# A change to a kernel

A Trainium2 kernel in Tile. Each change is traced through the code before it is run; then its result is given, and at the end why.

## The inputs

From the reference program:

~~~python
D_MODEL = 1024
BATCH = 1
SEQ = 1024
DEPTH = 2
HEAD_DIM = 64
N_HEADS_A = 8
N_HEADS_B = 8
N_KV_HEADS_B = 2
DILATED_BRANCHES = ((128, 1), (512, 4), (2048, 16))
WINDOW_B = 128
REL_BUCKETS = 32
REL_MAX_DIST = 1024
N_REL_HEADS = N_HEADS_A + N_HEADS_B
D_ATTN_IN = (3 * N_HEADS_A + N_HEADS_B + 2 * N_KV_HEADS_B) * HEAD_DIM
D_ATTN_OUT = (N_HEADS_A + N_HEADS_B) * HEAD_DIM
RWKV_HEAD = 64
RWKV_HEADS = D_MODEL // RWKV_HEAD
DECAY_LORA = 64
AAA_LORA = 64
GATE_LORA = 128
D_FF = 4 * D_MODEL
N_ATTN_LAYERS = (DEPTH + 1) // 2
N_RWKV_LAYERS = DEPTH // 2
NORM_EPS = 1e-6
GN_EPS = 64e-5
NEG_INF = -1e30
kernel_name = 'hybrid_dilated_swa_rwkv7_encoder'
F32 = jnp.float32
_drawn_inputs = setup_inputs
def setup_inputs(seed: int = 0) -> dict:
    key = jax.random.key(seed)
    ks = iter(jax.random.split(key, 40))
    def nrm(shape, scale):
        return scale * jax.random.normal(next(ks), shape, F32)
    NA, NR, D = N_ATTN_LAYERS, N_RWKV_LAYERS, D_MODEL
    return {
        'x': nrm((BATCH, SEQ, D), 1.0),
        'rel_table': nrm((REL_BUCKETS, N_REL_HEADS), 0.5),
        'norm_g': 1.0 + nrm((DEPTH, 4, D), 0.05),
        'attn_w_in': nrm((NA, D, D_ATTN_IN), D ** -0.5),
        'attn_sink': nrm((NA, N_HEADS_B), 0.5),
        'attn_w_out': nrm((NA, D_ATTN_OUT, D), D_ATTN_OUT ** -0.5),
        'rk_mu_prev': jax.random.uniform(next(ks), (NR, 6, D), F32, 0.0, 0.5),
        'rk_mu_next': jax.random.uniform(next(ks), (NR, 6, D), F32, 0.0, 0.5),
        'rk_w_r': nrm((NR, D, D), D ** -0.5),
        'rk_w_k': nrm((NR, D, D), D ** -0.5),
        'rk_w_v': nrm((NR, D, D), D ** -0.5),
        'rk_w_o': nrm((NR, D, D), D ** -0.5),
        'rk_k_k': 0.85 + nrm((NR, D), 0.05),
        'rk_k_a': 1.0 + nrm((NR, D), 0.05),
        'rk_r_k': nrm((NR, RWKV_HEADS, RWKV_HEAD), 0.1),
        'rk_gn_w': 1.0 + nrm((NR, D), 0.05),
        'rk_gn_b': nrm((NR, D), 0.02),
        'rk_w0': -2.0 + nrm((NR, 2, D), 1.0),
        'rk_w1': nrm((NR, 2, D, DECAY_LORA), D ** -0.5),
        'rk_w2': nrm((NR, 2, DECAY_LORA, D), 0.1 * DECAY_LORA ** -0.5),
        'rk_a0': nrm((NR, 2, D), 0.5),
        'rk_a1': nrm((NR, 2, D, AAA_LORA), D ** -0.5),
        'rk_a2': nrm((NR, 2, AAA_LORA, D), 0.5 * AAA_LORA ** -0.5),
        'rk_g1': nrm((NR, 2, D, GATE_LORA), D ** -0.5),
        'rk_g2': nrm((NR, 2, GATE_LORA, D), GATE_LORA ** -0.5),
        'mlp_w1': nrm((DEPTH, D, D_FF), D ** -0.5),
        'mlp_w2': nrm((DEPTH, D_FF, D), D_FF ** -0.5),
    }
def setup_inputs(seed=0):
    import zlib
    import numpy as np
    out = dict(_drawn_inputs(seed))
    spreads = {}
    factors = {'attn_sink': 8.0, 'rk_gn_b': 5.948, 'rk_w1': 5.927, 'rk_w2': 6.125}
    for name, (base, spread) in spreads.items():
        noise = np.random.default_rng([zlib.crc32(name.encode()), seed]).standard_normal(out[name].shape)
        drawn = base * np.exp(spread * noise) if base else spread * noise
        out[name] = __import__('jax').numpy.asarray(drawn.astype(out[name].dtype))
    for name, factor in factors.items():
        out[name] = (out[name] * factor).astype(out[name].dtype)
    return out
~~~

## The kernel

This version passes the check below. Parts that the changes do not touch are left out, as marked.

~~~python
import numpy as np
from contextlib import ExitStack
import concourse.bass as bass
import concourse.tile as tile
from concourse import mybir
F32 = mybir.dt.float32
F32R = mybir.dt.float32r
AF = mybir.ActivationFunctionType
ALU = mybir.AluOpType
AX = mybir.AxisListType
PSUM = bass.MemoryType.PSUM
DRAM = bass.MemoryType.DRAM
P = 128
T = 1024
# ... lines 15 to 20 left out
def fsl(i, n):
    return slice(i * n, (i + 1) * n)
class Ctx:
    pass
def setup_consts(tc, ctx, ap):
    nc = tc.nc
    g = Ctx()
    cp = ctx.enter_context(tc.tile_pool(name="consts", bufs=1))
    g.ident = cp.tile([P, P], F32, name="ident")
    nc.sync.dma_start(out=g.ident, in_=ap["c_ident"])
# ... lines 31 to 42 left out
def norm_feed(tc, g, es, grow, put, bank=None):
    nc = tc.nc
    sp = es.enter_context(tc.tile_pool(name="nf", bufs=2, side="right"))
    if bank is None:
        pp = es.enter_context(tc.tile_pool(name="nfp", bufs=2, space=PSUM, side="right"))
        bank = lambda: pp.tile([P, 512], F32, tag="pt", name="pt")
    grow_t = sp.tile([P, D], F32, name="ngrow", bufs=1)
    nc.gpsimd.dma_start(out=grow_t, in_=grow.partition_broadcast(P))
    def feed(tt, h):
# ... lines 52 to 55 left out
        nc.vector.scalar_tensor_tensor(out=un, in0=h, scalar=r, in1=grow_t, op0=ALU.mult, op1=ALU.mult)
        for hf in range(2):
            ps = bank().rearrange("p (k t) -> p k t", t=P)
            for k4 in range(4):
                nc.tensor.transpose(ps[:, k4, :], un[:, fsl(4 * hf + k4, P)], g.ident)
            put(tt, fsl(hf, 4), ps)
    return feed
def split_u(tc, es, es_f, g, grow):
# ... lines 64 to 67 left out
    def put(tt, kts, ps):
        o = (slice(None), kts, fsl(tt, P))
        nc.scalar.activation(uhi[o], ps, AF.Copy)
# ... lines 71 to 76 left out
def split_w(nc, raw, hi, lo):
    nc.scalar.activation(hi, raw, AF.Copy)
# ... lines 79 to 86 left out
def factor(nc, term, blocks, x_tile, hi, lo, add, sub):
# ... lines 88 to 90 left out
        add.tensor_tensor(out=y, in0=x, in1=blocks[term[2]], op=ALU.add if term[1] == "+" else ALU.subtract)
        x = y
    nc.scalar.activation(hi, x, AF.Copy)
    sub.tensor_tensor(out=lo, in0=x, in1=hi, op=ALU.subtract)
def mlp_u(tc, g, es_t, es_u, es_f, grow):
# ... lines 96 to 101 left out
    def put(tt, kts, ps):
        nc.scalar.activation(u[:, kts, fsl(tt, P)], ps, AF.Copy)
        if tt < 4 and kts.start == 0:
            hi, lo = (t[:, :, fsl(tt, P)] for t in r.t[2])
            nc.scalar.activation(hi, ps, AF.Copy)
# ... lines 107 to 126 left out
def mlp(tc, g, es_t, es_u, mu, mj, h_dram, w1, w2, grow, tail):
    nc = tc.nc
    NP = FF // P // 2
    dve, pool = nc.vector, nc.gpsimd
    with ExitStack() as es:
        dp = es.enter_context(tc.tile_pool(name="m_hd", bufs=1, space=DRAM))
        hd = [dp.tile([P, 2, T], F32, name=f"hd{p}") for p in range(NP)]
        pw = es.enter_context(tc.tile_pool(name="m_w3", bufs=1))
        p1 = es.enter_context(tc.tile_pool(name="m_p1", bufs=1))
        ps = [es.enter_context(tc.tile_pool(name=f"m_ps{i}", bufs=n, space=PSUM, side=s))
              for i, (n, s) in enumerate(((6, "left"), (2, "right")))]
# ... lines 138 to 145 left out
        hp, w2s = {}, {}
        HTAG = (2, 3, 0, 1, 4, 5, 2, 3, 0, 1, 4, 5, 0, 2, 3, 2)
        def load2(s):
            if s < NP and s not in w2s:
# ... lines 150 to 152 left out
                if s >= 4:
                    hp[s] = p2t(f"h{HTAG[s]}")
                    nc.sync.dma_start(out=hp[s], in_=hd[p])
# ... lines 156 to 167 left out
        hs, ch = {}, {}
        def run1(p, m, w):
            c = ch.setdefault(p, {})
# ... lines 171 to 175 left out
            if m in (2, 5):
                c[m] = p1.tile([P, 512], F32, tag=f"q{m}", name="q", bufs=2)
                nc.scalar.activation(c[m], bank, AF.Copy)
# ... lines 179 to 201 left out
            if m == 6 and p < NP - 4:
                nc.sync.dma_start(out=hd[p], in_=hs[p])
# ... lines 204 to 232 left out
        hp.update({s: hs[order[s]] for s in range(4)})
# ... lines 234 to 239 left out
        def prep2(s, m, c):
            ab = [hp[s][:, f, fsl(t, 512)] for t in range(2) for f in range(2)]
# ... lines 242 to 251 left out
        def take(m):
            for i, sign in Seven.TO[m]:
                for j in range(4):
                    a = acc[i][:, j]
                    if i not in begun:
                        nc.scalar.activation(a, banks[j], AF.Copy)
# ... lines 258 to 281 left out
        for s in range(cuts[-1], NP):
# ... lines 283 to 294 left out
            for h in range(2):
                for f in range(2):
                    for x, (hi, lo), e in ((w2s, t[1], pool), (hp, t[0], dve)):
                        x, hi, lo = x[s][:, f, fsl(h, 512)], hi[f][h], lo[f][h]
                        nc.scalar.activation(hi, x, AF.Copy)
# ... lines 300 to 303 left out
        bk = {}
        def product(tt):
            bk[tt] = [pm() for _ in range(2)]
            n, o = tt // 4, fsl(tt % 4, P)
            for i, (a, b) in enumerate(fac):
                for f in range(2):
                    for h in range(2):
                        mm3(nc, bk[tt][h], a[0][f][n][:, o], a[1][f][n][:, o], b[0][f][h], b[1][f][h],
                            i + f == 0, i == len(fac) - 1 and f == 1)
        st = {}
        def sums(tt):
# ... lines 315 to 322 left out
            for h in range(2):
                dve.tensor_tensor(out=y[h], in0=y[h], in1=bk[tt][h], op=ALU.add)
# ... lines 325 to 327 left out
        def residual(tt):
            hr, sq, y, r = st[tt]
            for h in range(2):
                o = fsl(h, 512)
                dve.scalar_tensor_tensor(out=sq[:, o], in0=y[h], scalar=r, in1=grow_t[:, o], op0=ALU.mult, op1=ALU.mult)
# ... lines 333 to 347 left out
def bias_tables(tc, es, ap, bd_a, bd_b):
    nc = tc.nc
    sp = es.enter_context(tc.tile_pool(name="bt", bufs=1))
    pp = es.enter_context(tc.tile_pool(name="btp", bufs=2, space=PSUM))
    dp = es.enter_context(tc.tile_pool(name="btd", bufs=1, space=DRAM))
    row = dp.tile([16, NA + WB], F32, name="bd_r")
# ... lines 354 to 362 left out
        ps = pp.tile([P, 512], F32, tag="ps", name="ps")
# ... lines 364 to 370 left out
def skew(bd, h, off, pitch, rows, cols):
    base = bd[h]
    return bass.AP(base.tensor, base.offset + off + rows - 1, [[pitch - 1, rows], [1, cols]])
def attention(tc, g, ap, ocd):
    nc = tc.nc
    with ExitStack() as es:
        dp = es.enter_context(tc.tile_pool(name="a_d", bufs=1, space=DRAM))
# ... lines 378 to 402 left out
                    ps = pp.tile([P, 512], F32, tag="ps", name="ps")
# ... lines 404 to 410 left out
        cp = es.enter_context(tc.tile_pool(name="a_c", bufs=2))
# ... lines 412 to 414 left out
        sp = es.enter_context(tc.tile_pool(name="a_s", bufs=5))
# ... lines 416 to 430 left out
        def make_q(widx):
            qs = [qp.tile([P, T], F32R, tag=f"q{j}", name=f"q{j}") for j in range(2)]
            for half, ps in project(widx):
                for j in range(2):
                    a, b = fsl(j, HD), fsl(1 - j, HD)
                    o = qs[j][:, fsl(half, 512)]
                    nc.scalar.activation(o[a], ps[a], AF.Copy, scale=-0.125)
                    nc.vector.scalar_tensor_tensor(out=o[b], in0=ps[a], scalar=-0.125, in1=o[a],
                                                   op0=ALU.mult, op1=ALU.subtract)
            return qs
        def make_k(widx):
            ks = [qp.tile([P, T], F32R, tag=f"k{j}", name=f"k{j}") for j in range(2)]
            kl = [qp.tile([P, T], F32R, tag=f"kl{j}", name=f"kl{j}") for j in range(2)]
            for half, ps in project(widx):
                hs = fsl(half, 512)
                for j in range(2):
                    a, b = fsl(j, HD), fsl(1 - j, HD)
                    nc.scalar.activation(ks[j][a, hs], ps[a], AF.Copy)
                    nc.vector.tensor_tensor(out=kl[j][a, hs], in0=ps[a], in1=ks[j][a, hs], op=ALU.subtract)
                    nc.scalar.activation(ks[j][b, hs], ps[a], AF.Copy)
# ... lines 451 to 454 left out
        def banded(tiles, q, k, bias, vtile, vcols, mneg, sink=None, W=256):
            po = None
            for i, (qsl, ksl, blocks, boff) in enumerate(tiles):
# ... lines 458 to 463 left out
                s = sp.tile([P, W], F32, tag="S", name="S")
                nc.vector.tensor_tensor_reduce(out=s[:, :n], in0=ps[:, :n], in1=bias[:, boff:boff + n], scale=1.0,
                                               scalar=BIGNEG, op0=ALU.add, op1=ALU.min, accum_out=mneg[:, i:i + 1])
                if sink is not None:
# ... lines 468 to 472 left out
                for b in range(nb):
                    nc.tensor.transpose(pt[:, fsl(b, P)], s[:, fsl(b, P)], g.ident)
                nc.scalar.activation(st[:, :n], pt[:, :n], AF.Copy)
# ... lines 476 to 482 left out
        def normalise(po, j, n, out, dall):
# ... lines 484 to 487 left out
            nc.vector.tensor_tensor(out=out, in0=po[:, :n, o0:o0 + HD],
                                    in1=rec[:, :n].unsqueeze(2).to_broadcast([P, n, HD]), op=ALU.mult)
        t1 = []
        for tt in range(TT):
            k0 = min(max(0, P * tt - 64), T - 256)
            bl = (7, 8) if tt == 0 else (9, 10) if tt == TT - 1 else (tt - 1, tt)
            t1.append(((P * tt, P, 1), (k0, 256, 1), bl, k0 - P * tt + P))
        t2 = [((512 * hf + r, P, 4), (r, 256, 4), (2 * r, 2 * r + 1), P * (1 - hf)) for hf in range(2) for r in range(4)]
        t3 = [((r, P, 8), (r, P, 8), (r,), 0) for r in range(8)]
        for pr in range(4):
# ... lines 498 to 517 left out
            for j in range(2):
# ... lines 519 to 527 left out
                for tiles, bias, vt, o in ((t1, b1, v1, o1), (t2, b2, v2, o2), (t3, b3, v3, o3)):
# ... lines 529 to 554 left out
            os_ = [o[:, :, :128].rearrange("p t (h c) -> p t h c", h=2) for o in (o1, n2, n3)]
            for w, o in zip(ws, os_):
                nc.vector.tensor_tensor(out=w, in0=w, in1=sm, op=ALU.mult)
            for i in range(3):
                e = nc.vector if i == 0 else nc.gpsimd
                for j in range(2):
                    e.tensor_tensor(out=os_[i][:, :, j], in0=os_[i][:, :, j],
                                    in1=ws[i][:, :, j].unsqueeze(2).to_broadcast([P, TT, HD]), op=ALU.mult)
# ... lines 563 to 573 left out
        nc.vector.tensor_scalar(out=nsk, in0=sk, scalar1=-1.0, scalar2=None, op0=ALU.mult)
# ... lines 575 to 579 left out
        for pr in range(4):
# ... lines 581 to 584 left out
            for j in range(2):
# ... lines 586 to 591 left out
                for i0, po in banded(tb, qs[j], kb[kv], bb, vb, vcols, mneg, nsk[:, h:h + 1], 384):
# ... lines 593 to 597 left out
                    nc.vector.tensor_tensor(out=oc[:, sl, fsl(j, HD)], in0=po[:, :, o0:o0 + HD],
                                            in1=dall[:, sl].unsqueeze(2).to_broadcast([P, 4, HD]), op=ALU.mult)
            nc.sync.dma_start(out=ocd[4 + pr], in_=oc)
def mix_out(tc, g, layer, o_tile, w_dram, h_in, natural, sink):
    nc = tc.nc
    with ExitStack() as es:
# ... lines 604 to 619 left out
        def split(tt, hf):
# ... lines 621 to 623 left out
            if natural:
                src = pp.tile([P, 4, P], F32, tag="t", name="t")
                for k4 in range(4):
                    nc.tensor.transpose(src[:, k4, :], oc[:, 4 * hf + k4, :], g.ident)
            nc.scalar.activation(oh[:, ks], src, AF.Copy)
# ... lines 629 to 649 left out
        for tt in range(TT):
# ... lines 651 to 663 left out
            if tt < lead:
                y, junk = junk, [ins[tt][0][:, fsl(i, 4)] for i in range(2)]
                for i in range(2):
                    nc.scalar.activation(y[i], banks[tt][i], AF.Copy)
# ... lines 668 to 671 left out
            for i in range(2):
                o = fsl(i, 512)
                nc.vector.scalar_tensor_tensor(out=sq[:, o], in0=y[i], scalar=r, in1=grow_t[:, o], op0=ALU.mult,
                                               op1=ALU.mult)
                nc.vector.tensor_tensor(out=hr[:, o], in0=hr[:, o], in1=sq[:, o], op=ALU.add)
            sink(tt, hr)
RC = 64
HC = 8
HT = RC * HC
XP = 2 * (65 + 2 * RC)
# ... lines 682 to 684 left out
def rwkv_u(tc, g, es, ap):
# ... lines 686 to 695 left out
    nc.gpsimd.tensor_scalar(out=r.c0, in0=r.c0, scalar1=-1.0, scalar2=1.0, op0=ALU.mult, op1=ALU.add)
    def put(tt, kts, ps):
        nc.scalar.activation(u[:, kts, 1 + tt * P:1 + tt * P + P], ps, AF.Copy)
    r.put = put
    return r
def rwkv_proj(tc, g, ap, ru, dr):
    nc = tc.nc
    with ExitStack() as es:
        u, mu, c0 = ru.u, ru.mu, ru.c0
        def pool(name, bufs, side="right", st=es, space=None):
            kw = {"space": space} if space else {"side": side}
            return st.enter_context(tc.tile_pool(name=name, bufs=bufs, reuse_waits="tile", **kw))
        pc = pool("r_c", 1)
# ... lines 709 to 717 left out
        par = pc.tile([P, 9, KT], F32, name="par")
        nc.sync.dma_start(out=par, in_=ap["rk_par"])
        KK_, KA_, RK_ = 0, 1, 2
        oka = pc.tile([P, KT], F32, name="oka")
        nc.gpsimd.tensor_scalar(out=oka, in0=par[:, KA_], scalar1=-1.0, scalar2=1.0, op0=ALU.mult, op1=ALU.add)
        blk = pc.tile([P, P], F32, name="blk")
# ... lines 724 to 726 left out
        sg = [pc.tile([P, 2, T], F32R, name=f"sg{d}") for d in range(2)]
        def c64(x):
            return x.rearrange("p (c t) -> p c t", t=RC)
        def mix(c, kt, half, p, tag, bufs):
            at = lambda k: u[:, kt, half * 512 + k:half * 512 + 512 + k]
            x = psd.get("x", p0).tile([P, 512], F32, tag="x", name="x")
            nc.scalar.activation(x, at(1), AF.Copy, scale=c0[:, c, kt:kt + 1])
            for i in range(2):
                nc.vector.scalar_tensor_tensor(out=x, in0=at(2 * i), scalar=mu[:, i, c, kt:kt + 1], in1=x,
                                               op0=ALU.mult, op1=ALU.add)
            xh = p.tile([P, 512], F32R, tag=tag + "h", name=tag + "h", bufs=bufs)
            xl = p.tile([P, 512], F32R, tag=tag + "l", name=tag + "l", bufs=bufs)
            nc.scalar.activation(xh, x, AF.Copy)
            nc.vector.tensor_tensor(out=xl, in0=x, in1=xh, op=ALU.subtract)
            return xh, xl
        def stream(x_of, w, cols, tags, done):
            n = (cols.stop - cols.start) // P
            banks = [psd.get(t, pp).tile([P, 512], F32, tag=t, name="mm") for t in tags]
            for kt in range(KT):
                xh, xl = x_of(kt)
                wr = pw.tile([P, 512], F32, tag="wr", name="wr")[:, :n * P]
                nc.sync.dma_start(out=wr, in_=w[kt, :, cols])
                whi = pw.tile([P, 512], F32R, tag="wh", name="wh")[:, :n * P]
                wlo = pw.tile([P, 512], F32R, tag="wl", name="wl")[:, :n * P]
                nc.scalar.activation(whi, wr, AF.Copy)
# ... lines 752 to 759 left out
        def together(*streams):
            while next(streams[0], streams) is not streams:
# ... lines 762 to 775 left out
        def r_done(half):
            def done(pr, ps):
                o = po.tile([P, 512], F32, tag="o", name="o")
                nc.scalar.activation(o, ps, AF.Copy)
# ... lines 780 to 782 left out
        def k_done(half):
            def done(pr, ps):
                ks[pr, half] = pa.tile([P, 512], F32, tag="k", name="k", bufs=8)
                nc.scalar.activation(ks[pr, half], ps, AF.Copy)
            return done
        def v_done(half):
            def done(pr, ps):
# ... lines 790 to 792 left out
                nc.scalar.activation(o, ps, AF.Copy)
                nc.sync.dma_start(out=quad(dr.v, pr, half), in_=o)
                nc.gpsimd.tensor_tensor(out=y, in0=y, in1=o, op=ALU.mult)
                nc.sync.dma_start(out=quad(dr.y, pr, half), in_=y)
            return done
        def hidden(c, i, half):
            tgt = (tw, ta)[i]
            hs = fsl(half, 512)
            def done(_, ps):
                th = ph.tile([P, 512], F32, tag="th", name="th")
                nc.scalar.activation(th, ps, AF.Tanh if i == 0 else AF.Copy)
# ... lines 804 to 829 left out
        class Side:
# ... lines 831 to 840 left out
            def step(self):
                self.run = [x for x in self.run if next(x, 0) is None]
                for x in (self.new.pop(0) if self.new else ()):
                    if next(x, 0) is None:
                        self.run.append(x)
                return bool(self.new or self.run)
            def norm(self, nh, pr):
# ... lines 848 to 858 left out
                for c in range(4):
                    for h in range(2):
                        nc.tensor.matmul(ps[fsl(h, 64), fsl(c, P)], lhsT=rs[:, c, h:h + 1].to_broadcast([P, 64]), rhs=g.ident,
                                         start=True, stop=True)
                nc.vector.scalar_tensor_tensor(out=kk, in0=ks[pr, nh], scalar=par[:, KK_, pr:pr + 1], in1=ps,
                                               op0=ALU.mult, op1=ALU.mult)
                nc.sync.dma_start(out=quad(dr.rk, pr, nh)[:, 1], in_=kk)
            def unit(self, w, nh, pr, d):
# ... lines 867 to 877 left out
                a = pa.tile([P, HC, RC], F32, tag="a", name="a", bufs=2)
                nc.gpsimd.memset(cs[:, :, 0:1], 0.0)
                for i, (hid, o) in enumerate(((tw, rev(cs[:, :, 1:65])), (ta, rev(a)))):
# ... lines 881 to 883 left out
                    dr.last.append(nc.scalar.activation(o, c64(ps), AF.Sigmoid, bias=par[:, 5 + 2 * i + d, pr:pr + 1]))
                yield
                an = pa.tile([P, HC, RC], F32, tag="an", name="an", bufs=2)
                flat = cs.rearrange("p c t -> p (c t)")
                nc.vector.tensor_tensor_scan(out=flat, data0=m65, data1=flat, initial=0.0, op0=ALU.mult, op1=ALU.add)
                nc.vector.scalar_tensor_tensor(out=an, in0=a, scalar=-1.0, in1=rev(c64(kk)), op0=ALU.mult, op1=ALU.mult)
                nc.vector.tensor_scalar(out=a, in0=a, scalar1=par[:, KA_, pr:pr + 1], scalar2=oka[:, pr:pr + 1],
                                        op0=ALU.mult, op1=ALU.add)
                nc.gpsimd.tensor_tensor(out=a, in0=a, in1=rev(c64(k)), op=ALU.mult)
# ... lines 893 to 902 left out
                nc.scalar.activation(o, ps, AF.Copy)
                nc.sync.dma_start(out=quad(dr.g[d], pr, nh), in_=o)
                yield
                kr = pa.tile([P, 512], F32, tag="kr", name="kr", bufs=2)
                nc.vector.scalar_tensor_tensor(out=c64(kr), in0=rev(a), scalar=par[:, RK_, pr:pr + 1], in1=c64(w.r),
                                               op0=ALU.mult, op1=ALU.mult)
                ps = sm("s1")
                sd.last = nc.tensor.matmul(ps, lhsT=blk, rhs=kr, start=True, stop=True).ins
                yield
                if d == 0:
                    w.y = pa.tile([P, 512], F32, tag="y", name="y")
                nc.vector.tensor_tensor(out=w.y if d == 0 else kr, in0=ps, in1=o, op=ALU.mult)
                if d == 1:
                    nc.gpsimd.tensor_tensor(out=w.y, in0=w.y, in1=kr, op=ALU.add)
                    nc.sync.dma_start(out=quad(yb, pr, nh), in_=w.y)
        yb = dr.yb
        with ExitStack() as es_h:
            ph = pool("r_h", 2, "left", es_h)
            psd.update({n: pool(f"r_p{n}", b, st=es_h, space=PSUM) for n, b in (("s0", 1), ("s1", 1), ("x", 2))})
            for half in range(2):
                together(main(0, 0, half, 0, r_done(half)), gate_hidden(5, half))
                together(main(0, 0, half, 1, r_done(half)), hidden(1, 0, half), hidden(4, 1, half))
            del psd["x"]
        with ExitStack() as es_a:
            pa = pool("r_a", 2, "left", es_a)
            psd.update({n: pool(f"r_p{n}a", c, st=es_a, space=PSUM) for n, c in (("s0", 3), ("s1", 1))})
            sd = Side()
            def beside(main, n):
                acc = 0
                while True:
                    with (tc.issue_after(sd.last) if sd.last is not None else ExitStack()):
                        if next(main, 0) is not None:
                            return
                    acc += n
                    while acc >= 1:
                        sd.step()
                        acc -= 1
            pace = (1, 1, 1, 1.5)
            for half in range(2):
                for part in range(2):
                    beside(main(2, 1, half, part, k_done(half)), pace[2 * half + part - 1])
                    sd.part(half, range(4 * part, 4 * part + 4))
            beside(main(3, 2, 0, 0, v_done(0)), pace[3])
            while sd.step():
                pass
        for half, part in ((0, 1), (1, 0), (1, 1)):
            for _ in main(3, 2, half, part, v_done(half)):
                pass
def rwkv_scan(tc, g, ap, dr, yd):
    nc = tc.nc
    NS = T // P
    NX = 4 * (65 + 2 * RC)
    with ExitStack() as es:
        def pool(name, bufs, side="right", space=None):
            kw = {"space": space} if space else {"side": side}
            return es.enter_context(tc.tile_pool(name=name, bufs=bufs, reuse_waits="tile", **kw))
        NQ = 9
        sl = {}
        def slots(side, *ns):
            for n in ns:
                sl[n] = pool(f"s_q{n}", 1, side)
        slots("right", 3, 4)
        t2 = pool("s_2", 2)
        hp = pool("s_h", 3)
        lp = pool("s_l", 1)
        slots("right", 5, 6, 7)
        cp = pool("s_c", 1, "left")
        t1 = pool("s_1", 1, "left")
        te = pool("s_e", 2, "left")
        ip = pool("s_i", 1, "left")
        slots("left", 0, 1, 2, 8)
        psC = pool("s_pc", 1, space=PSUM)
        psA = pool("s_pa", 2, space=PSUM)
        psB = pool("s_pb", 1, space=PSUM)
        consts = {}
        for n in ("ones64", "center", "amask"):
            consts[n] = cp.tile([P, P], F32, name=n)
            nc.sync.dma_start(out=consts[n], in_=ap["c_" + n])
        par = cp.tile([P, 2, KT], F32, name="par")
        nc.sync.dma_start(out=par, in_=ap["rk_par"][:, 3:5])
        GW_, GB_ = 0, 1
# ... lines 984 to 996 stand in the diff
            return psB.tile([P, 512], F32, tag="B", name="B", bufs=1)
        def psl():
            return psB.tile([P, 512], F32, tag="L", name="L", bufs=1)
        def c64(x):
            return x.rearrange("p (c t) -> p c t", t=RC)
        def tokens(d, e, n):
            return slice(e * P, (e + n) * P) if d == 0 else slice((NS - e - n) * P, (NS - e) * P)
        def ordered(x, d):
            return (x if d == 0 else x[:, :, ::-1]).rearrange("p q (c t) -> p q c t", t=RC)
        def quad(x):
            return x.rearrange("p (q c) t -> p q c t", q=2)
        class Batch:
            def __init__(self, b):
                self.b, self.m, self.half = b, b // 2, b % 2
                self.slots = [Ctx() for _ in range(4)]
                self.xt = [None, None]
                self.nd = dp.tile([2, 32, 64, 64], F32, tag="nd", name="nd")
                self.xd = dp.tile([3, 2, 32, 32, 32], F32, tag="xd", name="xd")
        def prep(q, i):
            e = 4 * q.half + i
            w = q.slots[i]
            sp = sl[(4 * q.b + i) % NQ]
            w.af = sp.tile([P, 2, 4, 2, P], F32, tag="af", name="af")
            w.zr, w.bn = ([sp.tile([P, 4, 2, RC], F32, tag=f"{n}{d}", name=f"{n}{d}") for d in range(2)] for n in ("zr", "bn"))
            w.pc = [sp.tile([P, 4], F32, tag=f"pc{d}", name=f"pc{d}") for d in range(2)]
            for d in range(2):
                x = te.tile([P, NX], F32, tag="x", name="x")
                nc.sync.dma_start(out=x, in_=dr.x[d][q.m][:, e, :])
                rk = te.tile([P, 2, 2, P], F32, tag="rk", name="rk")
                nc.sync.dma_start(out=rk, in_=dr.rk[q.m][:, :, :, tokens(d, e, 1)])
# ... lines 1027 to 1033 stand in the diff
                zr = w.zr[d]
                nc.vector.tensor_tensor(out=quad(zr[:, :, 0]), in0=quad(cs[:, :, 0:64]), in1=ordered(rk[:, :, 1], d),
# ... lines 1036 to 1063 stand in the diff
                        nc.sync.dma_start(out=q.nd[j, fsl(i, 8)].transpose([1, 0, 2]),
                                          in_=afv[fsl(1 - j, 64), :, j, 0:64])
                yield
        def invert(q):
            nb = ip.tile([P, 32, 32], F32, tag="nb", name="nb")
            for i in range(2):
                nc.sync.dma_start(out=nb[fsl(i, 64)], in_=q.nd.rearrange("j u s t -> (j u) s t")[:, fsl(i, 32), fsl(i, 32)])
            tmp = ip.tile([P, 512], F32, tag="xtmp", name="xtmp")
            for t in range(30, 0, -1):
                n = 31 - t
                tv = tmp[:, :t * n].rearrange("p (a b) -> p a b", b=n)
                nc.vector.tensor_tensor(out=tv, in0=nb[:, 0:t, t:t + 1].to_broadcast([P, t, n]),
                                        in1=nb[:, t:t + 1, t + 1:32].to_broadcast([P, t, n]), op=ALU.mult)
                li = nc.vector.tensor_tensor(out=nb[:, 0:t, t + 1:32], in0=nb[:, 0:t, t + 1:32], in1=tv, op=ALU.add)
                if t % 2 == 0:
                    yield
            q.inv = li
            nc.gpsimd.memset(nb.rearrange("p s t -> p (s t)")[:, ::33], 1.0)
            nc.sync.dma_start(out=q.xd[0:2].rearrange("i j u s t -> (i j u) s t"), in_=nb)
            for th in range(2):
                xbt = ip.tile([P, 512], F32, tag="xtmp", name="xbt")[0:64].rearrange("p (t s) -> p t s", s=32)
                nc.scalar.activation(xbt, nb[0:64, :, fsl(th, 16)].transpose([0, 2, 1]), AF.Copy)
                nc.sync.dma_start(out=q.xd[2].rearrange("j u t s -> (j u) t s")[:, fsl(th, 16)], in_=xbt)
            for hf in range(2):
                xt = q.xt[hf] = ip.tile([P, 16, 32], F32, tag="xt", name="xt", bufs=2)
                for j in range(2):
                    for i in (2 * hf, 2 * hf + 1):
                        afv = q.slots[i].af.rearrange("p d c j t -> p (d c) j t")
                        for k in range(2):
                            nc.sync.dma_start(out=afv[fsl(2 - 2 * j + k, 32), :, j, fsl(k, 32)],
                                              in_=q.xd[k, j, fsl(i, 8)].transpose([1, 0, 2]))
                    nc.sync.dma_start(out=xt[fsl(2 - 2 * j, 32)], in_=q.xd[2, j, fsl(hf, 16)].transpose([1, 0, 2]))
                yield
        def post(q, i):
            e = 4 * q.half + i
            w, xt = q.slots[i], q.xt[i // 2]
            w.sv = lp.tile([P, 2, 4, 2, RC], F32, tag="sv", name="sv", bufs=3)
            sv = w.sv.rearrange("p d u j t -> p (d u) j t")
            ps = psb()
            for d in range(2):
                x = te.tile([P, 2, P], F32, tag="v", name="v")
                nc.sync.dma_start(out=x, in_=dr.v[q.m][:, :, tokens(d, e, 1)])
                if d == 1:
                    vr = te.tile([P, 2, P], F32, tag="v", name="vr")
                    nc.gpsimd.tensor_copy(vr, x[:, :, ::-1])
                    x = vr
                for u in range(4):
                    for j in range(2):
                        rows = fsl(j, 64)
                        nc.tensor.matmul(ps[rows, fsl(4 * d + u, RC)], lhsT=x[:, u // 2, fsl(u % 2, RC)],
# ... lines 1114 to 1120 stand in the diff
            psv = ps[:, 0:256].rearrange("p (u t) -> p u t", t=32)
            qs = ip.tile([P, 8, 32], F32, tag="qs", name="qs")
            for u in range(8):
                for j in range(2):
                    r1, r2 = fsl(2 - 2 * j, 32), fsl(3 - 2 * j, 32)
                    nc.tensor.matmul(psv[r2, u, :], lhsT=af[r1, u, j, 32:64], rhs=xt[r1, i % 2 * 8 + u, :], start=True,
                                     stop=True)
            for j in range(2):
                r2 = fsl(3 - 2 * j, 32)
                nc.scalar.activation(qs[r2], psv[r2], AF.Copy)
            yield
            ps = psb()
            psv = ps[:, 0:256].rearrange("p (u t) -> p u t", t=32)
            for u in range(8):
                for j in range(2):
                    r1, r2 = fsl(2 - 2 * j, 32), fsl(3 - 2 * j, 32)
                    nc.tensor.matmul(psv[r1, u, :], lhsT=qs[r2, u, :], rhs=af[r2, u, j, 32:64], start=True, stop=True)
            for j in range(2):
                r1 = fsl(2 - 2 * j, 32)
                nc.scalar.activation(af[r1, :, j, 32:64], psv[r1], AF.Copy)
            yield
        def scan(q, i, hs, side):
            w = q.slots[i]
            w.ot = t2.tile([P, 2, 2, 2, RC], F32, tag="ot", name="ot")
            for c in range(2):
                for pr in range(2):
                    for d in range(2):
                        with tc.high_priority(50):
                            ci = 2 * pr + d
                            u = 2 * pr + c
                            zr, bn, af, pc, sv = w.zr[d][:, u], w.bn[d][:, u], w.af[:, d, u], w.pc[d], w.sv[:, d, u]
# ... lines 1152 to 1172 stand in the diff
                            if not last:
# ... lines 1174 to 1189 stand in the diff
                                                 start=True, stop=h is None)
# ... lines 1191 to 1197 stand in the diff
                        side()
        def finish(q, i):
            e = 4 * q.half + i
            m = q.m
            w = q.slots[i]
            nat = [tokens(d, e, 1) for d in range(2)]
            gt = t2.tile([P, 2, 2, P], F32, tag="gt", name="gt", bufs=1)
            y = t2.tile([P, 2, 2, P], F32, tag="y", name="y", bufs=1)
            for d in range(2):
                nc.sync.dma_start(out=gt[:, d], in_=dr.g[d][m][:, :, nat[d]])
                nc.sync.dma_start(out=y[:, d], in_=(yh[m % 2] if q.half else dr.y[m])[:, :, nat[d]])
            ot = w.ot.rearrange("p d q c t -> p d q (c t)")
            sq = t2.tile([P, 2, 2, P], F32, tag="osq", name="osq", bufs=1)
            flat = sq.rearrange("p d q t -> p (d q t)")
            nc.scalar.activation(sq, ot, AF.Square)
            ps = psl()
            nc.tensor.matmul(ps, lhsT=consts["ones64"], rhs=flat, start=True, stop=True)
            yield
            nc.scalar.activation(flat, ps, AF.Ln, bias=gneps)
            nc.scalar.activation(flat, flat, AF.Exp, scale=-0.5)
            for pr in range(2):
                n = 2 * m + pr
                nc.vector.scalar_tensor_tensor(out=ot[:, :, pr], in0=ot[:, :, pr], scalar=par[:, GW_, n:n + 1],
                                               in1=sq[:, :, pr], op0=ALU.mult, op1=ALU.mult)
                nc.vector.scalar_tensor_tensor(out=gt[:, :, pr], in0=ot[:, :, pr], scalar=par[:, GB_, n:n + 1],
                                               in1=gt[:, :, pr], op0=ALU.add, op1=ALU.mult)
            nc.gpsimd.tensor_tensor(out=y, in0=y, in1=gt, op=ALU.add)
            for d in range(2):
                to = yd[2 * m:2 * m + 2, :, nat[d]].rearrange("q p t -> p q t") if q.half else yh[m % 2][:, :, nat[d]]
                nc.sync.dma_start(out=to, in_=y[:, d])
            yield
        yh = [dp.tile([P, 2, T], F32, name=f"yh{i}", bufs=1) for i in range(2)]
        class Bulk:
            def __init__(self):
                self.l = []
            def add(self, *gens):
                self.l.extend(gens)
            def step(self):
                while self.l:
                    if next(self.l[0], self) is not self:
                        return True
                    self.l.pop(0)
                return False
            def drain(self):
                while self.step():
                    pass
        def first(q):
            while q.xt[0] is None:
                next(q.gi)
                yield
        bs = [Batch(0)]
        b1, b2, b3 = Bulk(), Bulk(), Bulk()
        for i in range(4):
            b1.add(prep(bs[0], i))
        gi = invert(bs[0])
        b1.drain()
        for x in gi:
            if bs[0].xt[0] is not None:
                break
        b1.add(post(bs[0], 0))
        b1.drain()
        for G in range(4, NQ - 1):
            if G % 4 == 0:
                bs.append(Batch(G // 4))
            b1.add(prep(bs[G // 4], G % 4))
        b1.drain()
        NB = KT
        hs = None
        for G in range(4 * NB):
            b, i = G // 4, G % 4
            q = bs[b]
            if i == 0 and b % 2 == 0:
                hs = [None] * 4
            g2 = G + NQ - 1
            if G == 0:
                q.gi = gi
            if i == 1 and b + 1 < NB:
                bn = bs[b + 1]
                bn.gi = invert(bn)
                while not hasattr(bn, "inv"):
                    next(bn.gi)
# ... lines 1279 to 1287 left out
            if i == 1 and b + 1 < NB:
                b2.add(first(bn))
# ... lines 1290 to 1302 left out
def rwkv(tc, g, ap, es_u, ru, h_in, layer_out):
    with ExitStack() as es:
        dp = es.enter_context(tc.tile_pool(name="r_d", bufs=1, space=DRAM))
# ... lines 1306 to 1379 left out
def trunk(tc, ap, out):
    nc = tc.nc
    rows = lambda a: a.rearrange("(t p) d -> p t d", p=P)
    with ExitStack() as es:
        g = setup_consts(tc, es, ap)
        dp = es.enter_context(tc.tile_pool(name="resid", bufs=1, space=DRAM))
        h = [dp.tile([P, TT, D], F32, name=f"h{i}") for i in range(3)]
        ocd = dp.tile([KT, P, TT, P], F32, name="ocd")
        def layer_out(layer, o_tile, w, h_in, hd, natural, tail):
            with ExitStack() as es_m:
# ... lines 1390 to 1392 left out
                def sink(tt, t):
                    nc.sync.dma_start(out=hd[:, tt, :], in_=t)
# ... lines 1395 to 1402 left out
                mlp(tc, g, es_t, es_u, mu, mj, hd, ap["mlp_w1"][layer], ap["mlp_w2"][layer], ap["norm_g"][layer, 3], tail)
# ... lines 1404 to 1413 left out
        layer_out(0, lambda tt: ocd[:, :, tt, :].rearrange("k p c -> p k c"), ap["w_out"], rows(ap["x"]), h[0], True, tail0)
        es_f.close()
        rwkv(tc, g, ap, es_r, ru, h[1], lambda o_tile: layer_out(
            1, o_tile, ap["w_o"], h[1], h[2], False,
            lambda bank: lambda tt, t: nc.sync.dma_start(out=rows(out)[:, tt, :], in_=t)))
# ... lines 1419 to 1431 left out
~~~

## The check

Each version is built for the chip and then run in the instruction-level simulator with its race detector on. The run must end, and the outputs must be finite and agree with the reference within bounds. A version can fail by a data race, a semaphore race, a deadlock, NaN or inf, wrong values, a read of memory that it has not written, or a refusal by the build. The simulator fills memory that was never written with NaN and refuses most reads of bytes that still belong to an earlier tile. Tile gives a tile its slot at its first write; tiles of one tag take their slots in the order in which the code first writes them, while other ready work may be reordered; a deadlock over slots is found when the kernel is built. The race detector takes semaphore waits and drains, with what follows from them, as order. Queue order serves between TensorE's matmuls and transposes, except in the row-tile case below; on another engine it does not order a compute instruction's write after an earlier compute instruction's read, whatever the distance. It also counts as data races, when nothing orders them, two engines on one PSUM bank and 32-partition quadrant, reads included; two matmuls from different row tiles of one tiling mode into one bank and quadrant; and two Pool instructions in which different Q7 cores both read or both write the same 16 partitions, the cores being counted from each operand's start partition. A wait on an engine's compute instruction covers its earlier compute instructions. Most reads of SBUF or PSUM bytes last written under another tensor's name are refused, padding included.

## Change 1, to the kernel above

~~~diff
--- before.py
+++ after.py
@@ -984,13 +984,8 @@
         gneps = cp.tile([P, 1], F32, name="gneps")
         nc.vector.memset(gneps, GN_EPS)
         dp = es.enter_context(tc.tile_pool(name="s_d", bufs=2, space=DRAM))
-        hbd = [[t1.tile([P, P], F32, name=f"h{d}{i}") for i in range(2)] for d in range(4)]
-        ybd = [t1.tile([P, 2, RC], F32, name=f"y{d}") for d in range(4)]
-        for x in sum(hbd, ybd):
-            nc.gpsimd.memset(x, 0.0)
-        bk = t1.tile([P, 4, 2, 2, RC], F32, name="bk")
-        for j in range(2):
-            nc.gpsimd.memset(bk[fsl(1 - j, 64), :, j], 0.0)
+        hst = [[t1.tile([P, RC], F32, name=f"h{d}{i}") for i in range(2)] for d in range(4)]
+        yst = [t1.tile([P, RC], F32, name=f"y{d}") for d in range(4)]
         def psa():
             return psA.tile([P, 512], F32, tag="A", name="A")
         def psb():
@@ -1027,7 +1022,7 @@
                 cs = x[:, 0:4 * 65].rearrange("p (c t) -> p c t", t=65)
                 a = c64(x[:, 4 * 65:4 * (65 + RC)])
                 kd = c64(x[:, 4 * (65 + RC):])
-                ipr = te.tile([P, 4, RC], F32, tag="ipr", name="ipr", bufs=1)
+                ipr = te.tile([P, 4, RC], F32, tag="ipr", name="ipr")
                 nc.scalar.activation(ipr, cs[:, :, 1:65], AF.Exp, scale=KAPPA)
                 nc.scalar.activation(cs, cs, AF.Exp, scale=-KAPPA)
                 nc.gpsimd.tensor_copy(w.pc[d], cs[:, :, 64])
@@ -1036,28 +1031,30 @@
                                         op=ALU.mult)
                 nc.vector.tensor_tensor(out=quad(zr[:, :, 1]), in0=quad(cs[:, :, 1:65]), in1=ordered(rk[:, :, 0], d),
                                         op=ALU.mult)
+                bk = te.tile([P, 4, 3, RC], F32, tag="bk", name="bk")
+                nc.vector.tensor_tensor(out=bk[:, :, 1], in0=kd, in1=ipr, op=ALU.mult)
                 for j in range(2):
                     rows = fsl(j, 64)
-                    nc.vector.tensor_tensor(out=bk[rows, :, j, j], in0=kd[rows], in1=ipr[rows], op=ALU.mult)
-                    nc.gpsimd.tensor_tensor(out=bk[rows, :, j, 1 - j], in0=a[rows], in1=ipr[rows], op=ALU.mult)
+                    nc.gpsimd.tensor_tensor(out=bk[rows, :, 2 - 2 * j], in0=a[rows], in1=ipr[rows], op=ALU.mult)
+                pair = [bk[fsl(j, 64), :, 1 - j:3 - j].rearrange("p u a b -> p u (a b)") for j in range(2)]
                 yield
+                ps = [psa(), psa()]
+                for u in range(4):
+                    for j in range(2):
+                        nc.tensor.matmul(ps[j][:, fsl(u, P)], lhsT=pair[j][:, u],
+                                         rhs=zr[fsl(j, 64), u].rearrange("p a b -> p (a b)"), start=True, stop=True)
                 for j in range(2):
-                    ps = psa()
-                    for u in range(4):
-                        nc.tensor.matmul(ps[:, fsl(u, P)], lhsT=bk[:, u, j].rearrange("p a b -> p (a b)"),
-                                         rhs=zr[:, u].rearrange("p a b -> p (a b)"), start=True, stop=True)
                     o = w.af[:, d, :, j, :]
-                    nc.scalar.activation(o, ps.rearrange("p (u t) -> p u t", t=P), AF.Copy)
+                    nc.scalar.activation(o, ps[j].rearrange("p (u t) -> p u t", t=P), AF.Copy)
                     nc.gpsimd.tensor_tensor(out=o, in0=o, in1=consts["amask"].unsqueeze(1).to_broadcast([P, 4, P]),
                                             op=ALU.mult)
                     yield
-                for j in range(2):
-                    rows = fsl(j, 64)
-                    ps = psa()
-                    for u in range(4):
-                        nc.tensor.transpose(ps[:, fsl(u, RC)], bk[rows, u, j].rearrange("p a b -> p (a b)"),
-                                            g.ident[rows, rows])
-                    nc.scalar.activation(w.bn[d][:, :, j, :], c64(ps[:, 0:4 * RC]), AF.Copy)
+                ps = psa()
+                for u in range(4):
+                    for j in range(2):
+                        rows = fsl(j, 64)
+                        nc.tensor.transpose(ps[:, fsl(2 * u + j, RC)], pair[j][:, u], g.ident[rows, rows])
+                nc.scalar.activation(w.bn[d].rearrange("p u j t -> p (u j) t"), c64(ps), AF.Copy)
                 if d == 1:
                     afv = w.af.rearrange("p d c j t -> p (d c) j t")
                     for j in range(2):
@@ -1114,7 +1111,6 @@
                                          rhs=consts["center"][:, rows], start=True, stop=True)
             for j in range(2):
                 nc.scalar.activation(sv[fsl(j, 64), :, j, :], c64(ps[fsl(j, 64)]), AF.Copy)
-                nc.gpsimd.memset(sv[fsl(1 - j, 64), :, j, :], 0.0)
             yield
             af = w.af.rearrange("p d u j t -> p (d u) j t")
             ps = psb()
@@ -1152,21 +1148,22 @@
                             h = hs[ci]
                             ch = psC.tile([P, 512], F32, tag=f"c{ci}", name=f"c{ci}")
                             last = q.half == 1 and i == 3 and c == 1
-                            y = ybd[ci]
+                            y = yst[ci]
                             if h is not None and not last:
-                                hd = hp.tile([P, P], F32, tag=f"hd{ci}", name=f"hd{ci}", bufs=1)
+                                hd = hp.tile([P, RC], F32, tag=f"hd{ci}", name=f"hd{ci}", bufs=1)
                                 nc.scalar.activation(hd, h, AF.Copy, scale=pc[:, u:u + 1])
+                            hs_, os_ = [fsl(j, 64) for j in range(2)], [fsl(1 - j, 64) for j in range(2)]
                             for j in range(2):
-                                nc.tensor.matmul(ch[fsl(1 - j, 64), 0:64], lhsT=af[:, j, 0:64], rhs=sv[:, j, :],
+                                nc.tensor.matmul(ch[os_[j], 0:64], lhsT=af[hs_[j], j, 0:64], rhs=sv[hs_[j], j, :],
                                                  start=True, stop=h is None)
                             if h is not None:
                                 for j in range(2):
-                                    nc.tensor.matmul(ch[fsl(1 - j, 64), 0:64], lhsT=zr[:, 0, :], rhs=h[:, fsl(j, 64)],
+                                    nc.tensor.matmul(ch[os_[j], 0:64], lhsT=zr[hs_[j], 0, :], rhs=h[hs_[j], :],
                                                      start=False, stop=True)
-                            nc.scalar.activation(y[0:64, 1], ch[0:64, 0:64], AF.Copy)
-                            nc.vector.tensor_copy(y[64:128, 0], ch[64:128, 0:64])
+                            nc.scalar.activation(y[0:64], ch[0:64, 0:64], AF.Copy)
+                            nc.vector.tensor_copy(y[64:128], ch[64:128, 0:64])
                             for j in range(2):
-                                nc.tensor.matmul(ch[fsl(1 - j, 64), 64:128], lhsT=af[:, j, 0:64], rhs=y[:, j], start=True,
+                                nc.tensor.matmul(ch[os_[j], 64:128], lhsT=af[os_[j], j, 0:64], rhs=y[os_[j]], start=True,
                                                  stop=True)
                             nc.vector.tensor_copy(sv[64:128, 0, :], ch[64:128, 64:128])
                             nc.scalar.activation(sv[0:64, 1, :], ch[0:64, 64:128], AF.Copy)
@@ -1174,16 +1171,13 @@
                                 for j in range(2):
                                     nc.tensor.matmul(ch[fsl(j, 64), 128:192], lhsT=bn[:, j, :], rhs=sv[:, j, :], start=True,
                                                      stop=True)
-                                hn = hbd[ci][c]
-                                for j in range(2):
-                                    rows = cols = fsl(j, 64)
-                                    if h is None:
-                                        nc.vector.tensor_scalar(out=hn[rows, cols], in0=ch[rows, 128:192],
-                                                                scalar1=pc[rows, u:u + 1], scalar2=None, op0=ALU.mult)
-                                    else:
-                                        nc.vector.scalar_tensor_tensor(out=hn[rows, cols], in0=ch[rows, 128:192],
-                                                                       scalar=pc[rows, u:u + 1], in1=hd[rows, cols],
-                                                                       op0=ALU.mult, op1=ALU.add)
+                                hn = hst[ci][c]
+                                if h is None:
+                                    nc.vector.tensor_scalar(out=hn, in0=ch[:, 128:192], scalar1=pc[:, u:u + 1], scalar2=None,
+                                                            op0=ALU.mult)
+                                else:
+                                    nc.vector.scalar_tensor_tensor(out=hn, in0=ch[:, 128:192], scalar=pc[:, u:u + 1], in1=hd,
+                                                                   op0=ALU.mult, op1=ALU.add)
                                 hs[ci] = hn
                             for j in range(2):
                                 nc.tensor.matmul(ch[fsl(j, 64), 128:192], lhsT=sv[:, j, :], rhs=af[:, j, 64:128],
@@ -1191,7 +1185,7 @@
                             if h is not None:
                                 for j in range(2):
                                     rows = fsl(j, 64)
-                                    nc.tensor.matmul(ch[rows, 128:192], lhsT=h[:, rows], rhs=zr[:, 1, :], start=False,
+                                    nc.tensor.matmul(ch[rows, 128:192], lhsT=h[rows, :], rhs=zr[rows, 1, :], start=False,
                                                      stop=True)
                             o = w.ot[:, 0, pr, c, :] if d == 0 else w.ot[:, 1, pr, 1 - c, ::-1]
                             nc.scalar.activation(o, ch[:, 128:192], AF.Copy)
~~~

### Trace

1. The diff, hunk by hunk.
- Hunk 1: the `t1` state tiles `hbd` [128,128] and `ybd` [128,2,64] become `hst` and `yst`, both [128,64]. Their memsets go, as do the persistent `bk` and its memsets.
- Hunk 2: `ipr` loses `bufs=1` and takes the two slots of `te`.
- Hunk 3: `bk` becomes a `te` tile [128,4,3,64]. `pair[j]` is a 64-partition view of it. The `af` matmuls contract over 64 rows into two `psa()` tiles. The eight transposes go into one `psa()` tile, read by one activation.
- Hunk 4: the memset of the off-half of `sv` in `post` goes.
- Hunk 5: `hd` becomes [128,64]. The first three matmul groups in `scan` take 64-row operands and write `ch` (tags c0 to c3, one bank each).
- Hunk 6: `hn` is written by one 128-partition VectorE instruction.
- Hunk 7: the last accumulating matmul takes `h[rows, :]` and `zr[rows, 1, :]`.

2. Who writes `bk` before `pair` reads it? Slot 1 is written on all partitions by `out=bk[:, :, 1], in0=kd`. For j=0, `bk[0:64, :, 2]` gets `a*ipr`. For j=1, `bk[64:128, :, 0]` gets it. `pair[0]` is `bk[0:64, :, 1:3]`, that is [kd, a]. `pair[1]` is `bk[64:128, :, 0:2]`, that is [a, kd]. The old layout had kd at index j and a at index 1-j, which gives the same two orders. The corners never written, `bk[0:64,:,0]` and `bk[64:128,:,2]`, lie outside both views. The merge `(a b)` joins two adjacent runs of 64, so each `pair[j][:, u]` is a dense [64,128].

3. The GpSimd writes of `bk`. In each one `a[rows]`, `ipr[rows]` and the output start at the same partition, 0 or 64, as the removed line `out=bk[rows, :, j, 1 - j]` did. The j=0 write covers partitions 0 to 63 and the j=1 write covers 64 to 127, in different slots. No byte is shared between the two, and Tile tracks the readers on TensorE.

4. The `af` matmuls. `ps = [psa(), psa()]` takes both slots of tag A (`psA` has bufs 2). For u=0, j=0: lhsT starts at partition 0, K=64, output `ps[0][:, 0:128]`. For u=0, j=1: lhsT and rhs start at partition 64, output `ps[1][:, 0:128]`. For u=3 the columns are 384:512, the end of the bank. The Trainium skill, TensorE: Matmul & The Clock Gate, states that the row of the tile position comes from where the operands start in SBUF. So j=0 and j=1 are two row tiles. Each has its own live tile and therefore its own bank, which closes this place.

5. The third `psa()` needs a slot. It waits for `ps[0]` to be released, which follows the j=0 activation into `w.af`. That activation depends only on instructions written before this third `psa()`, matmuls already issued among them, so no cycle over slots forms.

6. The transposes. Before the change `ps = psa()` stood inside `for j in range(2)`, so each row half had its own tile. Now one `ps` serves both halves:
`nc.tensor.transpose(ps[:, fsl(2 * u + j, RC)], pair[j][:, u], g.ident[rows, rows])`.
- u=0, j=0: input partitions 0 to 63, `ident[0:64, 0:64]`, output partitions 0 to 127, columns 0:64.
- u=0, j=1: input partitions 64 to 127, `ident[64:128, 64:128]`, output partitions 0 to 127, columns 64:128.
- u=2, j=0 and j=1: columns 256:320 and 320:384.
- u=3, j=1: columns 448:512.
All eight fill one 2 KiB bank, and each covers all four quadrants.

7. Are consecutive transposes from different row tiles of one tiling mode? A transpose is a matmul in transpose mode. Both have 64 rows and the same shapes, one at row 0 and one at row 64. The Trainium skill, PSUM — Partial Sum Buffer, states that different row tiles may not access one bank at the same time, that software has to synchronise them, and that such writes into one bank and quadrant raise the collision error or give wrong sums.

8. Does anything order them? They are neighbours on the TensorE queue, with disjoint columns and no instruction between them. Tile gives two TensorE instructions queue order only, and the check does not accept queue order across row tiles. The j=1 transpose reads `bk[64:128]`, already waited for by the matmuls of step 4, and no wait on the j=0 transpose follows from that. The pair (u=0, j=0) and (u=0, j=1) is thus an unordered pair of writes into one bank and quadrant. It is first issued in `prep(bs[0], 0)` at d=0, and again in every `prep`. This is a data race on every schedule.

9. Operand legality there: fp32 in, fp32 out, output [128,64] from input [64,128], lhs and identity starting on the same partition. `c64(ps)` is [128,8,64] and `w.bn[d]` merged as `(u j)` is [128,8,64], with index 2u+j matching the column block. The build has nothing to refuse in these lines.

10. The removed memset of `sv`. `post` now writes only `sv[rows j, :, j, :]`. The first group reads `sv[hs_[j], j, :]`, which is exactly that half. The off-halves are written by `tensor_copy(sv[64:128, 0, :], ...)` and `activation(sv[0:64, 1, :], ...)` before the full reads `sv[:, j, :]` in the 128:192 groups. No unwritten byte is read.

11. `yst` and `hst` without memsets. `y[0:64]` and `y[64:128]` are both written from `ch` before `rhs=y[os_[j]]`. `hn` is written on all 128 partitions before `hs[ci] = hn` makes it the next `h`. On the first chunk `h is None` and nothing reads the state. `hd` [128,64] matches `h`. In `scalar_tensor_tensor`, `pc` and `hd` both start at partition 0, and only one tensor input is in PSUM.

12. Row tiles in `scan`. First group: j=0 reads rows 0 to 63 and writes `ch[64:128]`, j=1 reads rows 64 to 127 and writes `ch[0:64]`. The quadrants differ. The `zr` group keeps the same mapping, so each half accumulates from the row tile that started it. The third group uses `os_[j]` for both: rows 64 to 127 now write `ch[64:128, 64:128]`, a quadrant earlier written from rows 0 to 63. It reads `y[64:128]`, copied by VectorE from `ch[64:128, 0:64]`, so semaphore waits stand between the two. The same chain holds for the other half through the ScalarE copy.

13. Hunk 7: `h[rows, :]` and `zr[rows, 1, :]` write `ch[rows, 128:192]` from row tile j. The matmul before it has K=128, another tiling mode. The earlier 64-row writes from the opposite row tile are ordered by the waits through `y` and `sv`. The old block-diagonal `h[:, rows]` had zeros outside `rows`, so the sum is unchanged.

14. Space. New: `bk` 3072 bytes twice and a second `ipr` slot of 1024. Gone: old `bk` 4096, `hbd` down by 2048, `ybd` by 1024, `hd` by 1024. That is 7168 added against 8192 freed, so SBUF use falls. PSUM tags are unchanged.

15. Weighing. The build should accept the version, since space falls and the operands are legal. The reads in steps 2, 10 and 11 are covered, and the `scan` groups are ordered or sit in different quadrants. The one fault is that of steps 6 to 8: transposes from row tiles 0 and 64 interleaved into one bank, certain on every schedule and met in the first `prep`, before `post` or `scan` run. The forecast is a data race reported on that PSUM bank.

Verdict before the run: it fails with a data race (chance of passing: 6 in 100).

### Result

The version failed with a data race.

~~~text
PsumBankConflict: PSUM bank conflict (core 0): PE WRITE(A_17587) and the earlier PE WRITE(A_17587) both use PSUM bank 4, partitions 0-31, and nothing orders them: the earlier instruction is PE instruction #7677 and engine PE is only synchronized with PE instructions through #7667. PSUM collision: two Tensor Engine matmuls from different row tiles (stationary operands at SBUF partitions 0 and 64, tiling mode 64x128) write the same PSUM bank quadrant (partitions 0-127 and 0-127) without ordering. The PE array runs different row tiles of one tiling mode concurrently; on trn2 this is NRT error 1004 (PSUM_COLLISION) at 4 or more fp32 columns per matmul and silently wrong sums at 1-2 columns.
Prior Instruction I-17588 :  PE Matmult wait:S[Activation_49]>=1861 out=[dt.float32@A_17587_set:[[512, 128], [1, 64]]] in=[dt.float32@ident_58_set:[[128, 64], [1, 64]], dt.float32@bk_17569_set+64:[[768, 64], [1, 128]]] start_tensor_calc=True stop_tensor_calc=True is_transpose=True tile_size=(64, 128) tile_position=(0, 0) 
Current Instruction I-17589 :  PE Matmult out=[dt.float32@A_17587_set+64:[[512, 128], [1, 64]]] in=[dt.float32@ident_58_set+8256:[[128, 64], [1, 64]], dt.float32@bk_17569_set+49152:[[768, 64], [1, 128]]] start_tensor_calc=True stop_tensor_calc=True is_transpose=True tile_size=(64, 128) tile_position=(64, 0) 
~~~

## Trying a fix

Steps 6 to 8 found this fault. I-17588 at tile_position=(0, 0) reads `bk` from partition 0, I-17589 at (64, 0) from partition 64; both write A_17587 in bank 4, with PE synchronized only through #7667, before #7677. Each row half needs its own `psa()` tile; the row mapping printed in `scan` is already safe.

~~~diff
--- before.py
+++ after.py
@@ -1050,10 +1050,10 @@
                                             op=ALU.mult)
                     yield
-                ps = psa()
-                for u in range(4):
-                    for j in range(2):
-                        rows = fsl(j, 64)
-                        nc.tensor.transpose(ps[:, fsl(2 * u + j, RC)], pair[j][:, u], g.ident[rows, rows])
-                nc.scalar.activation(w.bn[d].rearrange("p u j t -> p (u j) t"), c64(ps), AF.Copy)
+                for j in range(2):
+                    rows = fsl(j, 64)
+                    ps = psa()
+                    for u in range(4):
+                        nc.tensor.transpose(ps[:, fsl(u, RC)], pair[j][:, u], g.ident[rows, rows])
+                    nc.scalar.activation(w.bn[d][:, :, j, :], c64(ps[:, 0:4 * RC]), AF.Copy)
                 if d == 1:
                     afv = w.af.rearrange("p d c j t -> p (d c) j t")
~~~

Each `ps` now receives transposes from one row half, and two live tiles never share a bank. Its slot is reused only after a ScalarE read of the earlier tile, so waits order the row tiles. Four `psa()` tiles per direction pass through two slots, each released by an activation already written, so no slot cycle forms; SBUF is unchanged. The remaining risk is a fault in `scan` that the early stop hid, though its halves use separate quadrants or waits. Chance of passing: 87 in 100.

The patched version passed the check.

The run confirms that one `psa()` tile per row half closes the conflict, and the check met no second fault; the patched version was not run on a chip. The patch cures the fault: two row tiles no longer write one bank unordered. It gives up the single tile and single activation for the eight transposes, so `w.bn[d]` again takes two, and keeps the rest of the change. No printed line shows another place to mend.

## Why change 1 failed

The deciding rule stands in the Trainium skill, PSUM — Partial Sum Buffer: different row tiles must not access one bank at once, and software has to order them. The passing kernel had the same 64-row transposes, protected by one `psa()` tile per j.

A chip would be harmed too: that page reports error 1004 at 4 or more fp32 columns per matmul, and these write 64 (not run on a chip).

The trace in hindsight. Steps 6 to 8 decided it, and they hold. The space sum recounts to 7168 bytes added and 8192 freed. Step 15's "met in the first `prep`" is likely; the message names no `prep` call. Step 3 did not count Q7 cores from the start partition and leaned on the removed line. The patched version keeps the GpSimd writes, the removal of the memsets and the `scan` matmuls, and it passed as a whole, which settles steps 2, 3 and 10 to 14 for the check, not for the chip.

To carry over. When a change merges matmul or transpose outputs into one PSUM tile, list each instruction's operand start partition and output quadrants. Operands at different row tiles of one tiling mode, such as partitions 0 and 64, writing the same quadrant need separate banks, or a wait or drain that orders one write after the other, even with disjoint columns.
